# A change to a kernel

A Trainium2 kernel in raw Bass. Each change is traced through the code before it is run; then its result is given, and at the end why.

## The inputs

From the reference program:

~~~python
D_MODEL = 1024
BATCH = 1
SEQ = 256
DEPTH = 2
D_MIX = D_MODEL
N_MIXERS = 4
D_GROUP = D_MIX // N_MIXERS
HEADS_PER_MIXER = 4
HEAD_DIM = D_GROUP // HEADS_PER_MIXER
POOL_WINDOWS = (2, 4, 8, 16)
CONV_WIDTH = 3
CHUNK = 128
D_FF = 2816
D_IN = D_GROUP * 7
SPLITS = tuple(D_GROUP * i for i in (1, 2, 3, 4, 5, 6))
ALPHA = (2 * DEPTH) ** 0.25
BETA = (8 * DEPTH) ** -0.25
LN_EPS = 1e-5
kernel_name = "hybrid_headgroup_fourier_pool_conv_gmlp_encoder"
_drawn_inputs = setup_inputs
def setup_inputs(seed: int = 0) -> dict:
    key = jax.random.key(seed)
    ks = jax.random.split(key, 24)
    L = DEPTH
    def nrm(k, shape, scale):
        return jax.random.normal(k, shape, jnp.float32) * scale
    return {
        "x": nrm(ks[0], (BATCH, SEQ, D_MODEL), 1.0),
        "ffn1_w_gate": nrm(ks[1], (L, D_MODEL, D_FF), D_MODEL ** -0.5),
        "ffn1_w_up": nrm(ks[2], (L, D_MODEL, D_FF), D_MODEL ** -0.5),
        "ffn1_w_down": nrm(ks[3], (L, D_FF, D_MODEL), BETA * D_FF ** -0.5),
        "ln1_g": 1.0 + nrm(ks[4], (L, D_MODEL), 0.05),
        "ln1_b": nrm(ks[5], (L, D_MODEL), 0.02),
        "mix_w_in": nrm(ks[6], (L, D_MODEL, D_IN), D_MODEL ** -0.5),
        "pool_w": nrm(ks[7], (L, HEADS_PER_MIXER, HEAD_DIM, HEAD_DIM), HEAD_DIM ** -0.5),
        "pool_scale": 1.0 + nrm(ks[8], (L, D_GROUP), 0.1),
        "conv_w": nrm(ks[9], (L, CONV_WIDTH, D_GROUP), CONV_WIDTH ** -0.5),
        "gmlp_ln_g": 1.0 + nrm(ks[10], (L, D_GROUP), 0.05),
        "gmlp_ln_b": nrm(ks[11], (L, D_GROUP), 0.02),
        "gmlp_w_s": nrm(ks[12], (L, HEADS_PER_MIXER, CHUNK, CHUNK), CHUNK ** -0.5),
        "gmlp_b_s": 1.0 + nrm(ks[13], (L, HEADS_PER_MIXER, CHUNK), 0.02),
        "mix_w_out": nrm(ks[14], (L, D_MIX, D_MODEL), BETA * D_MIX ** -0.5),
        "ln2_g": 1.0 + nrm(ks[15], (L, D_MODEL), 0.05),
        "ln2_b": nrm(ks[16], (L, D_MODEL), 0.02),
        "ffn2_w_gate": nrm(ks[17], (L, D_MODEL, D_FF), D_MODEL ** -0.5),
        "ffn2_w_up": nrm(ks[18], (L, D_MODEL, D_FF), D_MODEL ** -0.5),
        "ffn2_w_down": nrm(ks[19], (L, D_FF, D_MODEL), BETA * D_FF ** -0.5),
        "ln3_g": 1.0 + nrm(ks[20], (L, D_MODEL), 0.05),
        "ln3_b": nrm(ks[21], (L, D_MODEL), 0.02),
    }
def setup_inputs(seed=0):
    import zlib
    import numpy as np
    out = dict(_drawn_inputs(seed))
    spreads = {}
    factors = {'pool_scale': 10.966, 'gmlp_ln_g': 17.499, 'gmlp_ln_b': 43.366, 'gmlp_b_s': 22.001}
    for name, (base, spread) in spreads.items():
        noise = np.random.default_rng([zlib.crc32(name.encode()), seed]).standard_normal(out[name].shape)
        drawn = base * np.exp(spread * noise) if base else spread * noise
        out[name] = __import__('jax').numpy.asarray(drawn.astype(out[name].dtype))
    for name, factor in factors.items():
        out[name] = (out[name] * factor).astype(out[name].dtype)
    return out
~~~

## The kernel

This version passes the check below. Parts that the changes do not touch are left out, as marked.

~~~python
from contextlib import ExitStack
import numpy as np
import concourse.bass as bass
from concourse import mybir
ALU = mybir.AluOpType
ACT = mybir.ActivationFunctionType
F32 = mybir.dt.float32
F32R = mybir.dt.float32r
P = 128
LAYERS = 2
SEQ = 256
D = 1024
DFF = 2816
GROUP = 256
HEADS = 4
HEAD = GROUP // HEADS
# ... lines 17 to 19 left out
LN_EPS = 1e-5
TT = SEQ // P
KT = D // P
HALF = D // 2
CT = GROUP // P
CHUNKS = DFF // P
W = 1024
MIX_PAIRS = 8
MIX_SINGLES = 6
PAIRS = 2 * CHUNKS + MIX_PAIRS
SINGLES = 2 * CHUNKS + MIX_SINGLES
FFN_PAIR0 = (0, CHUNKS + MIX_PAIRS)
FFN_SINGLE0 = (0, CHUNKS + MIX_SINGLES)
MIX_PAIR0 = CHUNKS
MIX_SINGLE0 = CHUNKS
LAST_SINGLE = (CHUNKS - 1, CHUNKS + MIX_SINGLES - 1, SINGLES - 1)
STAGES = 3
LN_COUNTS = 6
MIX_COUNTS = 21
def build(nc, x, ffn_pairs, ffn_singles, mix_pairs, mix_singles, ln_params, v_params, gate_bias,
          pool_w, small, spatial_w, ident_c, dft_channels, dft_tokens, pool_matrix, out):
    with ExitStack() as ctx:
        def sb(name, shape, dt=F32):
            return ctx.enter_context(nc.sbuf_tensor(name, shape, dt))
        def sem(name):
            return ctx.enter_context(nc.semaphore(name))
        raw_pair = sb("raw_pair", [P, 2, 2 * W])
        raw_single = sb("raw_single", [P, 2, W])
        hi_pair = sb("hi_pair", [P, 2, 2, W], F32R)
        lo_pair = sb("lo_pair", [P, 2, 2, W], F32R)
        hi_single = sb("hi_single", [P, 2, W], F32R)
        lo_single = sb("lo_single", [P, 2, W], F32R)
        x_tok = sb("x_tok", [P, TT, D])
        xT_hi = sb("xT_hi", [P, KT, SEQ], F32R)
        xT_lo = sb("xT_lo", [P, KT, SEQ], F32R)
        res = sb("res", [P, D])
        res_hi = sb("res_hi", [P, TT, D], F32R)
        res_lo = sb("res_lo", [P, TT, D], F32R)
        silu_g = sb("silu_g", [P, 2, SEQ])
        hid = sb("hid", [P, 2, SEQ])
        hid_hi = sb("hid_hi", [P, 2, SEQ], F32R)
# ... lines 61 to 69 stand in the diff
        bias_s = sb("bias_s", [P, CT, CHUNK])
        pool_bd = sb("pool_bd", [P, CT, P])
        chan = sb("chan", [P, 4 * CT])
        ws = sb("ws", [P, HEADS, CHUNK])
        ident = sb("ident", [P, P])
# ... lines 75 to 82 left out
        v_mid = sb("v_mid", [P, GROUP])
# ... lines 84 to 86 left out
        conv = sb("conv", [P, SEQ])
        mixed = sb("mixed", [P, CT, SEQ])
        y_full = sb("y_full", [P, CT, SEQ])
        yT_hi = sb("yT_hi", [P, KT, SEQ], F32R)
# ... lines 91 to 97 stand in the diff
        pair_used, single_used = sem("pair_used"), sem("single_used")
        x_landed = [sem(f"x_landed{t}") for t in range(TT)]
        x_ready = sem("x_ready")
        transposed = sem("transposed")
        xT_hi_ready, xT_lo_ready = sem("xT_hi_ready"), sem("xT_lo_ready")
        res_step, res_ready = sem("res_step"), sem("res_ready")
        silu_ready, hid_step, hid_ready = sem("silu_ready"), sem("hid_step"), sem("hid_ready")
        acc_done = sem("acc_done")
        ln_step, var_ready, std_ready = sem("ln_step"), sem("var_ready"), sem("std_ready")
        const_landed, ident_landed = sem("const_landed"), sem("ident_landed")
        ident_ready, bd_zeroed, pad_zeroed = sem("ident_ready"), sem("bd_zeroed"), sem("pad_zeroed")
        params_landed = sem("params_landed")
        mix_step = sem("mix_step")
        p_ready, aT_ready, y1_ready = sem("p_ready"), sem("aT_ready"), sem("y1_ready")
        v_var_ready, v_std_ready, v_ready = sem("v_var_ready"), sem("v_std_ready"), sem("v_ready")
        c_ready, z_ready = sem("c_ready"), sem("z_ready")
        dft1_done, pool_done, dft2_done = sem("dft1_done"), sem("pool_done"), sem("dft2_done")
        pooled_ready, pool_w_done, scaled_ready = sem("pooled_ready"), sem("pool_w_done"), sem("scaled_ready")
        spatial_done, mixed_ready = sem("spatial_done"), sem("mixed_ready")
        ya_hi_ready, ya_ready, yb_ready = sem("ya_hi_ready"), sem("ya_ready"), sem("yb_ready")
        yc_ready, yd_ready = sem("yc_ready"), sem("yd_ready")
        stored = sem("stored")
        dve_passed, pool_passed = sem("dve_passed"), sem("pool_passed")
        FREE_PAIR_TILES = 4
        FREE_SINGLES = 2
        PARAM_LOADS = 9
        CONST_LOADS = 3
        def pair_tiles(l, n, i=0):
            return (2 * PAIRS) * l + 2 * n + 4 * i
        def singles(l, n, i=0):
            return SINGLES * l + n + 2 * i
        def pair_loads(l, n, i=0):
            return (PAIRS // 2) * l + n // 2 + i
        def single_loads(l, n, i=0):
            return (SINGLES // 2) * l + n // 2 + i
        block = ctx.enter_context(nc.Block())
# ... lines 134 to 141 stand in the diff
            def ffn_pair(l, f, j, i=0):
                load_pair(l, FFN_PAIR0[f] + j, ffn_pairs[f, (l * CHUNKS + j) + 2 * i], i)
            def ffn_single(l, f, j, i=0):
                load_single(l, FFN_SINGLE0[f] + j, ffn_singles[f, (l * CHUNKS + j) + 2 * i], i)
            def mix_pair(l, g):
                load_pair(l, MIX_PAIR0 + g, mix_pairs[l * MIX_PAIRS + g])
            def mix_single(l, g):
                load_single(l, MIX_SINGLE0 + g, mix_singles[l * MIX_SINGLES + g])
            for t in range(TT):
                sp.dma_start(x_tok[:, t, :], x[t * P:(t + 1) * P, :]).then_inc(x_landed[t], 16)
# ... lines 152 to 185 left out
        def _(pool):
# ... lines 187 to 193 left out
            def residual(l, s):
                scale = ALPHA if s == 1 else 2 * ALPHA
                for t in range(TT):
                    n = TT * STAGES * l + TT * s + t
                    pool.wait_ge(x_ready, 2 * n + 2)
                    if t > 0:
                        pool.wait_ge(res_ready, n)
                    nc.gpsimd.sem_inc(pool_passed, 1)
                    nc.gpsimd.tensor_scalar(res[:, :], x_tok[:, t, :], scale, 0.0, ALU.mult, ALU.add)\
                        .then_inc(res_step, 1)
                    pool.wait_ge(res_step, 2 * n + 1)
                    nc.gpsimd.sem_inc(pool_passed, 1)
                    nc.gpsimd.tensor_scalar(res_hi[:, t, :], res[:, :], 1.0, 0.0, ALU.mult, ALU.add)\
                        .then_inc(res_step, 1)
                    pool.wait_ge(res_step, 2 * n + 2)
                    nc.gpsimd.tensor_tensor(res_lo[:, t, :], res[:, :], res_hi[:, t, :].bitcast(F32),
                                            ALU.subtract).then_inc(res_ready, 1)
            with pool.Fori(0, LAYERS) as l:
                residual(l, 0)
                pool.dma_start(ln[:, :, :], ln_params[l].partition_broadcast(P)).then_inc(params_landed, 16)
                pool.dma_start(vln[:, :, :], v_params[l].partition_broadcast(P)).then_inc(params_landed, 16)
                for hh in range(2):
                    at = slice(hh * HEAD, (hh + 1) * HEAD)
                    pool.dma_start(bias_s[at, :, :], gate_bias[l, hh].partition_broadcast(HEAD))\
                        .then_inc(params_landed, 16)
                    pool.dma_start(pool_bd[at, :, at], pool_w[l, hh]).then_inc(params_landed, 16)
                pool.dma_start(chan[:, :], small[l]).then_inc(params_landed, 16)
                pool.dma_start(ws[:, 0:2, :], spatial_w[l, :, 0:2, :]).then_inc(params_landed, 16)
                pool.dma_start(ws[:, 2:4, :], spatial_w[l, :, 2:4, :]).then_inc(params_landed, 16)
                residual(l, 1)
                residual(l, 2)
        @block.scalar
        def _(act):
# ... lines 227 to 234 stand in the diff
            def hi_of_single(l, n, i=0):
# ... lines 236 to 253 stand in the diff
                    .then_inc(silu_ready, 1)
            def ffn(l, f, after_20, after_21):
                def step(j, i=0):
                    silu(l, f, j, i)
                    hi_of_pair(l, FFN_PAIR0[f] + j + 2, i)
                    hi_of_single(l, FFN_SINGLE0[f] + j + 1, i)
                step(0)
                with act.Fori(0, 9) as i:
                    step(1, i)
                    step(2, i)
                step(19)
                silu(l, f, 20)
                after_20()
                silu(l, f, 21)
                after_21()
# ... lines 269 to 277 stand in the diff
                def mix_single(g):
                    hi_of_single(l, MIX_SINGLE0 + g)
                def into_mixer_20():
                    mix_pair(0)
# ... lines 282 to 293 stand in the diff
                for t in range(TT):
                    act.wait_ge(pair_used, pair_tiles(l, MIX_PAIR0 + 2) + FREE_PAIR_TILES)
# ... lines 296 to 302 stand in the diff
                act.wait_ge(pair_used, pair_tiles(l, MIX_PAIR0 + 4) + FREE_PAIR_TILES)
                copy(c_gate[:, :], work[:, 1, 0:SEQ]).then_inc(c_ready, 1)
                mix_pair(5)
                for t in range(TT):
                    act.wait_ge(dft1_done, TT * l + t + 1)
                    copy(y1[:, t, :], acc[:, TT + t, :]).then_inc(y1_ready, 1)
                mix_single(2)
                act.wait_ge(pair_used, pair_tiles(l, MIX_PAIR0 + 5) + FREE_PAIR_TILES)
                act.wait_ge(z_ready, CT * l + 1)
                copy(c_gate[:, :], work[:, 3, 0:SEQ]).then_inc(c_ready, 1)
# ... lines 313 to 318 left out
                copy(yT_hi[:, 0:2, :], acc[:, 1, :].rearrange("p (c n) -> p c n", c=CT))\
                    .then_inc(ya_hi_ready, 1)
                mix_pair(7)
                act.wait_ge(pool_w_done, l + 1)
                act.wait_ge(yc_ready, CT * l + CT)
                for c in range(CT):
                    nc.scalar.activation(y_full[:, c, :], work[:, 3, c * SEQ:(c + 1) * SEQ], ACT.Copy,
                                         scale=chan[:, c:c + 1]).then_inc(scaled_ready, 1)
                mix_single(4)
# ... lines 328 to 342 stand in the diff
                        .then_inc(lo_pair_ready, 1)
            def lo_of_single(l, n, i=0):
                dve.wait_ge(hi_single_ready, singles(l, n, i) + 1)
# ... lines 346 to 393 stand in the diff
                dve.wait_ge(silu_ready, n + 1)
                b = j % 2
                up = work[:, 2 * b + 1, 0:SEQ]
                nc.vector.tensor_tensor(hid[:, b, :], silu_g[:, b, :], up, ALU.mult).then_inc(hid_step, 1)
                dve.wait_ge(hid_step, 2 * n + 1)
                nc.vector.tensor_copy(hid_hi[:, b, :], hid[:, b, :]).then_inc(hid_step, 1)
# ... lines 400 to 406 stand in the diff
                    lo_of_single(l, FFN_SINGLE0[f] + j + 1, i)
                step(0)
                with dve.Fori(0, 9) as i:
                    step(1, i)
                    step(2, i)
# ... lines 412 to 417 stand in the diff
            nc.vector.sem_inc(lo_single_ready, FREE_SINGLES)
            for t in range(TT):
                dve.wait_ge(x_landed[t], 16)
# ... lines 421 to 429 stand in the diff
                def mix_single(g):
                    lo_of_single(l, MIX_SINGLE0 + g)
# ... lines 432 to 450 stand in the diff
                dve.wait_ge(pair_used, pair_tiles(l, MIX_PAIR0 + 2) + FREE_PAIR_TILES)
                for t in range(TT):
                    dve.wait_ge(p_ready, TT * l + t + 1)
# ... lines 454 to 465 stand in the diff
                def conv_group(c, h_at, b_at):
                    dve.wait_ge(c_ready, CT * l + c + 1)
                    nc.vector.tensor_tensor(z_pad[:, 1:SEQ + 1], c_gate[:, :], h_at, ALU.mult).then_inc(z_ready, 1)
# ... lines 469 to 471 left out
                    chain(nc.vector.tensor_scalar(conv[:, :], z_pad[:, 0:SEQ], w(0), None, ALU.mult))
                    for k in (1, 2):
                        chain(nc.vector.scalar_tensor_tensor(conv[:, :], z_pad[:, k:k + SEQ], w(k), conv[:, :],
                                                             ALU.mult, ALU.add))
                    dve.wait_ge(single_used, singles(l, MIX_SINGLE0 + c) + 1 + FREE_SINGLES)
                    chain(nc.vector.tensor_tensor(y_full[:, c, :], conv[:, :], b_at, ALU.mult))
                    chain(nc.vector.tensor_copy(yT_hi[:, 4 + c, :], y_full[:, c, :]))
                    nc.vector.tensor_tensor(yT_lo[:, 4 + c, :], y_full[:, c, :], yT_hi[:, 4 + c, :].bitcast(F32),
                                            ALU.subtract).then_inc(yc_ready, 1)
# ... lines 481 to 486 left out
                for c in range(CT):
                    last = nc.vector.tensor_tensor(
# ... lines 489 to 494 left out
                nc.vector.tensor_tensor(yT_lo[:, 0:2, :], acc[:, 1, :].rearrange("p (c n) -> p c n", c=CT),
                                        yT_hi[:, 0:2, :].bitcast(F32), ALU.subtract).then_inc(ya_ready, 1)
# ... lines 497 to 499 left out
                nc.vector.tensor_tensor(yT_lo[:, 2:4, :], y_full[:, :, :], yT_hi[:, 2:4, :].bitcast(F32),
                                        ALU.subtract).then_inc(yb_ready, 1)
                mix_single(4)
                dve.wait_ge(pair_used, pair_tiles(l, MIX_PAIR0 + 6) + FREE_PAIR_TILES)
                dve.wait_ge(mixed_ready, CT * (l + 1))
                dve.wait_ge(yb_ready, l + 1)
                chain(nc.vector.tensor_tensor(y_full[:, :, :], mixed[:, :, :],
                                              work[:, 1, :].rearrange("p (c n) -> p c n", c=CT), ALU.mult))
                chain(nc.vector.tensor_copy(yT_hi[:, 6:8, :], y_full[:, :, :]))
                nc.vector.tensor_tensor(yT_lo[:, 6:8, :], y_full[:, :, :], yT_hi[:, 6:8, :].bitcast(F32),
                                        ALU.subtract).then_inc(yd_ready, 1)
                assert count[0] == MIX_COUNTS, count
# ... lines 512 to 539 stand in the diff
                    for h in range(2):
                        cols = slice(h * HALF, (h + 1) * HALF)
                        nc.tensor.matmul(acc[:, 2 * t + h, :], ident_r[:, :], res_hi[:, t, cols],
                                         start=True, stop=False)
                        nc.tensor.matmul(acc[:, 2 * t + h, :], ident_r[:, :], res_lo[:, t, cols],
                                         start=False, stop=False)
            def channels_major(l, n, a, dst, i=0):
                pe.wait_ge(lo_pair_ready, pair_tiles(l, n, i) + a + 1 + FREE_PAIR_TILES)
                for k in range(KT):
                    at = slice(k * P, (k + 1) * P)
                    last = exact(dst, hi_pair[:, n % 2, a, at], lo_pair[:, n % 2, a, at],
# ... lines 551 to 606 stand in the diff
                    n = MIX_SINGLE0 + c
                    pe.wait_ge(lo_single_ready, singles(l, n) + 1 + FREE_SINGLES)
                    for k in range(KT):
                        at = slice(k * P, (k + 1) * P)
                        last = exact(work[:, 2, c * SEQ:(c + 1) * SEQ], hi_single[:, n % 2, at],
                                     lo_single[:, n % 2, at], xT_hi[:, k, :], xT_lo[:, k, :],
                                     k == 0, k == KT - 1)
                    last.then_inc(single_used, 1)
                channels_major(l, MIX_PAIR0 + 3, 0, work[:, 1, 0:SEQ])
# ... lines 616 to 619 left out
                for t in range(TT):
                    for c in range(CT):
                        last = nc.tensor.matmul(acc[:, TT + t, c * 2 * P:(c + 1) * 2 * P],
                                                aT[:, c, t * P:(t + 1) * P], dft_ch[:, :], start=True, stop=True)
                    last.then_inc(dft1_done, 1)
# ... lines 625 to 629 left out
                for g in range(HEADS):
                    dst = work[(g % 2) * HEAD:(g % 2 + 1) * HEAD, 0, (g // 2) * SEQ:(g // 2 + 1) * SEQ]
                    for t in range(TT):
                        last = nc.tensor.matmul(dst, p_tok[:, t, g * HEAD:(g + 1) * HEAD], pool_m[:, g, t, :],
# ... lines 634 to 637 left out
                for g in range(HEADS):
                    for t in range(TT):
                        col = (g // 2) * SEQ + t * P
                        dst = acc[(g % 2) * HEAD:(g % 2 + 1) * HEAD, 0, col:col + P]
                        last = nc.tensor.matmul(dst, v_tok[:, t, g * HEAD:(g + 1) * HEAD], ws[:, g, :],
# ... lines 643 to 645 left out
                for c in range(CT):
                    for t in range(TT):
                        for part in range(2):
                            col = c * 2 * P + part * P
                            last = nc.tensor.matmul(acc[:, 1, c * SEQ:(c + 1) * SEQ], y1[:, t, col:col + P],
                                                    dft_tok[:, part, t, :], start=(t == 0 and part == 0),
                                                    stop=(t == TT - 1 and part == 1))
                last.then_inc(dft2_done, 1)
# ... lines 654 to 658 left out
                for c in range(CT):
                    last = nc.tensor.matmul(work[:, 3, c * SEQ:(c + 1) * SEQ], pool_bd[:, c, :],
                                            pooled[:, c, :], start=True, stop=True)
                last.then_inc(pool_w_done, 1)
                pe.wait_ge(mixed_ready, CT * (l + 1))
                pe.wait_ge(ya_ready, l + 1)
                residual(l, 1)
                def out_pair(g, k0):
# ... lines 667 to 689 stand in the diff
    ang = 2 * np.pi * np.outer(n, n) / HEAD
    ch = np.zeros((P, 2, 2, HEAD))
    for hh in range(2):
# ... lines 693 to 759 left out
~~~

## The check

Each version is built for the chip and then run in the instruction-level simulator with its race detector on. The run must end, and the outputs must be finite and agree with the reference within bounds. A version can fail by a data race, a semaphore race, a deadlock, NaN or inf, wrong values, a read of memory that it has not written, or a refusal by the build. The simulator fills memory that was never written with NaN and refuses most reads of bytes that still belong to an earlier tile.

## Change 1, to the kernel above

~~~diff
--- before.py
+++ after.py
@@ -61,9 +61,9 @@
         hid_lo = sb("hid_lo", [P, 2, SEQ], F32R)
         centred = sb("centred", [P, 2, HALF])
         stats = sb("stats", [P, 2, 6])
-        mean_var = sb("mean_var", [P, 2])
-        var_eps = sb("var_eps", [P, 1])
-        std = sb("std", [P, 1])
+        mean_var = sb("mean_var", [P, TT, 2])
+        var_eps = sb("var_eps", [P, TT])
+        std = sb("std", [P, TT])
         rstd = sb("rstd", [P, 1])
         ln = sb("ln", [P, 2 * STAGES, D])
         vln = sb("vln", [P, 2, GROUP])
@@ -91,7 +91,7 @@
         yT_lo = sb("yT_lo", [P, KT, SEQ], F32R)
         acc = ctx.enter_context(nc.psum_tensor("acc", [P, 2 * TT, HALF], F32))
         work = ctx.enter_context(nc.psum_tensor("work", [P, 4, HALF], F32))
-        pair_landed = [sem(f"pair_landed{i}") for i in range(2)]
+        pair_landed = [[sem(f"pair_landed{i}{a}") for a in range(2)] for i in range(2)]
         single_landed = [sem(f"single_landed{i}") for i in range(2)]
         hi_pair_ready, hi_single_ready = sem("hi_pair_ready"), sem("hi_single_ready")
         lo_pair_ready, lo_single_ready = sem("lo_pair_ready"), sem("lo_single_ready")
@@ -134,8 +134,10 @@
         @block.sync
         def _(sp):
             def load_pair(l, n, src, i=0):
-                sp.wait_ge(lo_pair_ready, pair_tiles(l, n, i) - 2 + FREE_PAIR_TILES)
-                sp.dma_start(raw_pair[:, n % 2, :], src).then_inc(pair_landed[n % 2], 16)
+                for a in range(2):
+                    sp.wait_ge(lo_pair_ready, pair_tiles(l, n, i) - 3 + a + FREE_PAIR_TILES)
+                    sp.dma_start(raw_pair[:, n % 2, a * W:(a + 1) * W], src[:, a * W:(a + 1) * W])\
+                        .then_inc(pair_landed[n % 2][a], 16)
             def load_single(l, n, src, i=0):
                 sp.wait_ge(lo_single_ready, singles(l, n, i) - 1 + FREE_SINGLES)
                 sp.dma_start(raw_single[:, n % 2, :], src).then_inc(single_landed[n % 2], 16)
@@ -227,8 +229,8 @@
             def copy(dst, src):
                 return nc.scalar.activation(dst, src, ACT.Copy)
             def hi_of_pair(l, n, i=0):
-                act.wait_ge(pair_landed[n % 2], 16 * pair_loads(l, n, i) + 16)
                 for a in range(2):
+                    act.wait_ge(pair_landed[n % 2][a], 16 * pair_loads(l, n, i) + 16)
                     act.wait_ge(pair_used, pair_tiles(l, n, i) - 3 + a + FREE_PAIR_TILES)
                     copy(hi_pair[:, n % 2, a, :], raw_pair[:, n % 2, a * W:(a + 1) * W])\
                         .then_inc(hi_pair_ready, 1)
@@ -236,18 +238,20 @@
                 act.wait_ge(single_landed[n % 2], 16 * single_loads(l, n, i) + 16)
                 act.wait_ge(single_used, singles(l, n, i) - 1 + FREE_SINGLES)
                 copy(hi_single[:, n % 2, :], raw_single[:, n % 2, :]).then_inc(hi_single_ready, 1)
-            def spread(l, s):
-                for t in range(TT):
-                    for h in range(2):
-                        n = 2 * TT * STAGES * l + 2 * TT * s + 2 * t + h
-                        act.wait_ge(transposed, n + 1)
-                        copy(xT_hi[:, 4 * h:4 * h + 4, t * P:(t + 1) * P],
-                             work[:, 2 * t + h, :].rearrange("p (k n) -> p k n", k=4)).then_inc(xT_hi_ready, 1)
-            def norm(l, s):
-                for t in range(TT):
-                    n = TT * STAGES * l + TT * s + t
-                    act.wait_ge(var_ready, n + 1)
-                    nc.scalar.activation(std[:, :], var_eps[:, :], ACT.Sqrt).then_inc(std_ready, 1)
+            def spread(l, s, t):
+                for h in range(2):
+                    n = 2 * TT * STAGES * l + 2 * TT * s + 2 * t + h
+                    act.wait_ge(transposed, n + 1)
+                    copy(xT_hi[:, 4 * h:4 * h + 4, t * P:(t + 1) * P],
+                         acc[:, 2 * t + h, :].rearrange("p (k n) -> p k n", k=4)).then_inc(xT_hi_ready, 1)
+            def deviation(l, s, t):
+                act.wait_ge(var_ready, TT * STAGES * l + TT * s + t + 1)
+                nc.scalar.activation(std[:, t:t + 1], var_eps[:, t:t + 1], ACT.Sqrt).then_inc(std_ready, 1)
+            def between_stages(l, s):
+                deviation(l, s, 0)
+                spread(l, s + 1, 0)
+                deviation(l, s, 1)
+                spread(l, s + 1, 1)
             def silu(l, f, j, i=0):
                 act.wait_ge(pair_used, pair_tiles(l, FFN_PAIR0[f] + j, i) + 1 + FREE_PAIR_TILES)
                 nc.scalar.activation(silu_g[:, j % 2, :], work[:, 2 * (j % 2), 0:SEQ], ACT.Silu)\
@@ -269,9 +273,10 @@
             act.wait_ge(ident_landed, 16)
             copy(ident_r[:, :], ident[:, :]).then_inc(ident_ready, 1)
             with act.Fori(0, LAYERS) as l:
-                spread(l, 0)
+                spread(l, 0, 0)
                 hi_of_pair(l, 0)
                 hi_of_pair(l, 1)
+                spread(l, 0, 1)
                 hi_of_single(l, 0)
                 def mix_pair(g):
                     hi_of_pair(l, MIX_PAIR0 + g)
@@ -282,12 +287,11 @@
                     hi_of_single(l, CHUNKS - 1)
                 def into_mixer_21():
                     mix_pair(1)
-                    mix_single(0)
                 def to_end_20():
                     hi_of_single(l, FFN_SINGLE0[1] + CHUNKS - 1)
                 ffn(l, 0, into_mixer_20, into_mixer_21)
-                norm(l, 0)
-                spread(l, 1)
+                between_stages(l, 0)
+                mix_single(0)
                 mix_single(1)
                 mix_pair(2)
                 mix_pair(3)
@@ -296,7 +300,8 @@
                     copy(p_tok[:, t, :], acc[:, t, 0:GROUP]).then_inc(p_ready, 1)
                 for t in range(TT):
                     act.wait_ge(v_var_ready, TT * l + t + 1)
-                    nc.scalar.activation(std[:, :], var_eps[:, :], ACT.Sqrt).then_inc(v_std_ready, 1)
+                    nc.scalar.activation(std[:, t:t + 1], var_eps[:, t:t + 1], ACT.Sqrt)\
+                        .then_inc(v_std_ready, 1)
                 act.wait_ge(pair_used, pair_tiles(l, MIX_PAIR0 + 3) + FREE_PAIR_TILES)
                 copy(aT[:, :, :], work[:, 0, :].rearrange("p (c n) -> p c n", c=CT)).then_inc(aT_ready, 1)
                 mix_pair(4)
@@ -328,15 +333,15 @@
                 mix_single(5)
                 hi_of_pair(l, FFN_PAIR0[1])
                 hi_of_pair(l, FFN_PAIR0[1] + 1)
+                between_stages(l, 1)
                 hi_of_single(l, FFN_SINGLE0[1])
-                norm(l, 1)
-                spread(l, 2)
                 ffn(l, 1, to_end_20, lambda: None)
-                norm(l, 2)
+                for t in range(TT):
+                    deviation(l, 2, t)
         @block.vector
         def _(dve):
-            def lo_of_pair(l, n, i=0):
-                for a in range(2):
+            def lo_of_pair(l, n, i=0, tiles=(0, 1)):
+                for a in tiles:
                     dve.wait_ge(hi_pair_ready, pair_tiles(l, n, i) + a + 1)
                     nc.vector.tensor_tensor(lo_pair[:, n % 2, a, :], raw_pair[:, n % 2, a * W:(a + 1) * W],
                                             hi_pair[:, n % 2, a, :].bitcast(F32), ALU.subtract)\
@@ -346,48 +351,54 @@
                 nc.vector.tensor_tensor(lo_single[:, n % 2, :], raw_single[:, n % 2, :],
                                         hi_single[:, n % 2, :].bitcast(F32), ALU.subtract)\
                     .then_inc(lo_single_ready, 1)
-            def spread(l, s):
-                for t in range(TT):
-                    for h in range(2):
-                        n = 2 * TT * STAGES * l + 2 * TT * s + 2 * t + h
-                        dve.wait_ge(xT_hi_ready, n + 1)
-                        at = (slice(None), slice(4 * h, 4 * h + 4), slice(t * P, (t + 1) * P))
-                        nc.vector.tensor_tensor(xT_lo[at],
-                                                work[:, 2 * t + h, :].rearrange("p (k n) -> p k n", k=4),
-                                                xT_hi[at].bitcast(F32), ALU.subtract).then_inc(xT_lo_ready, 1)
-            def norm(l, s):
-                eps = LN_EPS if s == 1 else 4 * LN_EPS
-                for t in range(TT):
-                    n = TT * STAGES * l + TT * s + t
-                    step = LN_COUNTS * n
-                    if t == 0:
-                        dve.wait_ge(acc_done, STAGES * l + s + 1)
-                    else:
-                        dve.wait_ge(single_used, singles(l, LAST_SINGLE[s]) + 1 + FREE_SINGLES)
-                    for h in range(2):
-                        nc.vector.bn_stats(stats[:, h, :], acc[:, 2 * t + h, :]).then_inc(ln_step, 1)
-                    dve.wait_ge(ln_step, step + 2)
-                    nc.vector.sem_inc(dve_passed, 1)
-                    nc.vector.bn_aggr(mean_var[:, :], stats[:, :, :].rearrange("p a b -> p (a b)"))\
+            def spread(l, s, t):
+                for h in range(2):
+                    dve.wait_ge(xT_hi_ready, 2 * TT * STAGES * l + 2 * TT * s + 2 * t + h + 1)
+                    at = (slice(None), slice(4 * h, 4 * h + 4), slice(t * P, (t + 1) * P))
+                    nc.vector.tensor_tensor(xT_lo[at],
+                                            acc[:, 2 * t + h, :].rearrange("p (k n) -> p k n", k=4),
+                                            xT_hi[at].bitcast(F32), ALU.subtract).then_inc(xT_lo_ready, 1)
+            def norm_stats(l, s, t):
+                step = LN_COUNTS * (TT * STAGES * l + TT * s + t)
+                if t == 0:
+                    dve.wait_ge(acc_done, STAGES * l + s + 1)
+                else:
+                    dve.wait_ge(single_used, singles(l, LAST_SINGLE[s]) + 1 + FREE_SINGLES)
+                for h in range(2):
+                    nc.vector.bn_stats(stats[:, h, :], acc[:, 2 * t + h, :]).then_inc(ln_step, 1)
+                dve.wait_ge(ln_step, step + 2)
+                nc.vector.sem_inc(dve_passed, 1)
+                nc.vector.bn_aggr(mean_var[:, t, :], stats[:, :, :].rearrange("p a b -> p (a b)"))\
+                    .then_inc(ln_step, 1)
+                dve.wait_ge(ln_step, step + 3)
+                nc.vector.tensor_scalar_add(var_eps[:, t:t + 1], mean_var[:, t, 1:2],
+                                            LN_EPS if s == 1 else 4 * LN_EPS).then_inc(var_ready, 1)
+            def norm_apply(l, s, t):
+                n = TT * STAGES * l + TT * s + t
+                step = LN_COUNTS * n
+                if s == 0 and t == 0:
+                    dve.wait_ge(params_landed, 16 * PARAM_LOADS * (l + 1))
+                for h in range(2):
+                    cols = slice(h * HALF, (h + 1) * HALF)
+                    nc.vector.scalar_tensor_tensor(centred[:, h, :], acc[:, 2 * t + h, :], mean_var[:, t, 0:1],
+                                                   ln[:, 2 * s, cols], ALU.subtract, ALU.mult)\
                         .then_inc(ln_step, 1)
-                    dve.wait_ge(ln_step, step + 3)
-                    nc.vector.tensor_scalar_add(var_eps[:, :], mean_var[:, 1:2], eps).then_inc(var_ready, 1)
-                    if s == 0 and t == 0:
-                        dve.wait_ge(params_landed, 16 * PARAM_LOADS * (l + 1))
-                    for h in range(2):
-                        cols = slice(h * HALF, (h + 1) * HALF)
-                        nc.vector.scalar_tensor_tensor(centred[:, h, :], acc[:, 2 * t + h, :], mean_var[:, 0:1],
-                                                       ln[:, 2 * s, cols], ALU.subtract, ALU.mult)\
-                            .then_inc(ln_step, 1)
-                        if h == 0:
-                            dve.wait_ge(std_ready, n + 1)
-                            nc.vector.reciprocal(rstd[:, :], std[:, :]).then_inc(ln_step, 1)
-                    for h in range(2):
-                        cols = slice(h * HALF, (h + 1) * HALF)
-                        dve.wait_ge(ln_step, step + 6)
-                        nc.vector.scalar_tensor_tensor(x_tok[:, t, cols], centred[:, h, :], rstd[:, :],
-                                                       ln[:, 2 * s + 1, cols], ALU.mult, ALU.add)\
-                            .then_inc(x_ready, 1)
+                    if h == 0:
+                        dve.wait_ge(std_ready, n + 1)
+                        nc.vector.reciprocal(rstd[:, :], std[:, t:t + 1]).then_inc(ln_step, 1)
+                for h in range(2):
+                    cols = slice(h * HALF, (h + 1) * HALF)
+                    dve.wait_ge(ln_step, step + 6)
+                    nc.vector.scalar_tensor_tensor(x_tok[:, t, cols], centred[:, h, :], rstd[:, :],
+                                                   ln[:, 2 * s + 1, cols], ALU.mult, ALU.add)\
+                        .then_inc(x_ready, 1)
+            def between_stages(l, s):
+                norm_stats(l, s, 0)
+                norm_apply(l, s, 0)
+                norm_stats(l, s, 1)
+                spread(l, s + 1, 0)
+                norm_apply(l, s, 1)
+                spread(l, s + 1, 1)
             def hidden(l, f, j, i=0):
                 n = 2 * CHUNKS * l + CHUNKS * f + j + 2 * i
                 dve.wait_ge(pair_used, pair_tiles(l, FFN_PAIR0[f] + j, i) + 2 + FREE_PAIR_TILES)
@@ -400,7 +411,7 @@
                 dve.wait_ge(hid_step, 2 * n + 2)
                 nc.vector.tensor_tensor(hid_lo[:, b, :], hid[:, b, :], hid_hi[:, b, :].bitcast(F32),
                                         ALU.subtract).then_inc(hid_ready, 1)
-            def ffn(l, f, after_20, after_21):
+            def ffn(l, f, after_20, before_21, after_21):
                 def step(j, i=0):
                     hidden(l, f, j, i)
                     lo_of_pair(l, FFN_PAIR0[f] + j + 2, i)
@@ -412,6 +423,7 @@
                 step(19)
                 hidden(l, f, 20)
                 after_20()
+                before_21()
                 hidden(l, f, 21)
                 after_21()
             nc.vector.sem_inc(lo_pair_ready, FREE_PAIR_TILES)
@@ -421,9 +433,10 @@
                 nc.vector.sem_inc(x_ready, 2)
             dve.wait_ge(pad_zeroed, 1)
             with dve.Fori(0, LAYERS) as l:
-                spread(l, 0)
+                spread(l, 0, 0)
                 lo_of_pair(l, 0)
                 lo_of_pair(l, 1)
+                spread(l, 0, 1)
                 lo_of_single(l, 0)
                 def mix_pair(g):
                     lo_of_pair(l, MIX_PAIR0 + g)
@@ -432,19 +445,20 @@
                 def into_mixer_20():
                     mix_pair(0)
                     lo_of_single(l, CHUNKS - 1)
+                def before_21():
+                    lo_of_pair(l, MIX_PAIR0 + 1, tiles=(0,))
                 def into_mixer_21():
-                    mix_pair(1)
-                    mix_single(0)
+                    lo_of_pair(l, MIX_PAIR0 + 1, tiles=(1,))
                 def to_end_20():
                     lo_of_single(l, FFN_SINGLE0[1] + CHUNKS - 1)
-                ffn(l, 0, into_mixer_20, into_mixer_21)
-                norm(l, 0)
-                spread(l, 1)
+                ffn(l, 0, into_mixer_20, before_21, into_mixer_21)
+                between_stages(l, 0)
                 count = [0]
                 def chain(ins):
                     count[0] += 1
                     ins.then_inc(mix_step, 1)
                     dve.wait_ge(mix_step, MIX_COUNTS * l + count[0])
+                mix_single(0)
                 mix_single(1)
                 mix_pair(2)
                 mix_pair(3)
@@ -454,12 +468,13 @@
                     v = acc[:, t, GROUP:2 * GROUP]
                     chain(nc.vector.bn_stats(stats[:, 0, :], v))
                     nc.vector.sem_inc(dve_passed, 1)
-                    chain(nc.vector.bn_aggr(mean_var[:, :], stats[:, 0, :]))
-                    nc.vector.tensor_scalar_add(var_eps[:, :], mean_var[:, 1:2], LN_EPS).then_inc(v_var_ready, 1)
-                    chain(nc.vector.scalar_tensor_tensor(v_mid[:, :], v, mean_var[:, 0:1], vln[:, 0, :],
+                    chain(nc.vector.bn_aggr(mean_var[:, t, :], stats[:, 0, :]))
+                    nc.vector.tensor_scalar_add(var_eps[:, t:t + 1], mean_var[:, t, 1:2], LN_EPS)\
+                        .then_inc(v_var_ready, 1)
+                    chain(nc.vector.scalar_tensor_tensor(v_mid[:, :], v, mean_var[:, t, 0:1], vln[:, 0, :],
                                                          ALU.subtract, ALU.mult))
                     dve.wait_ge(v_std_ready, TT * l + t + 1)
-                    chain(nc.vector.reciprocal(rstd[:, :], std[:, :]))
+                    chain(nc.vector.reciprocal(rstd[:, :], std[:, t:t + 1]))
                     nc.vector.scalar_tensor_tensor(v_tok[:, t, :], v_mid[:, :], rstd[:, :], vln[:, 1, :],
                                                    ALU.mult, ALU.add).then_inc(v_ready, 1)
                 mix_pair(4)
@@ -512,28 +527,29 @@
                 mix_single(5)
                 lo_of_pair(l, FFN_PAIR0[1])
                 lo_of_pair(l, FFN_PAIR0[1] + 1)
+                between_stages(l, 1)
                 lo_of_single(l, FFN_SINGLE0[1])
-                norm(l, 1)
-                spread(l, 2)
-                ffn(l, 1, to_end_20, lambda: None)
-                norm(l, 2)
+                ffn(l, 1, to_end_20, lambda: None, lambda: None)
+                for t in range(TT):
+                    norm_stats(l, 2, t)
+                    norm_apply(l, 2, t)
         @block.tensor
         def _(pe):
             def exact(dst, w_hi, w_lo, m_hi, m_lo, first, last):
                 nc.tensor.matmul(dst, w_hi, m_hi, start=first, stop=False)
                 nc.tensor.matmul(dst, w_hi, m_lo, start=False, stop=False)
                 return nc.tensor.matmul(dst, w_lo, m_hi, start=False, stop=last)
-            def spread(l, s):
-                for t in range(TT):
-                    for h in range(2):
-                        n = 2 * TT * STAGES * l + 2 * TT * s + 2 * t + h
-                        pe.wait_ge(x_ready, n + 1)
-                        for k in range(4):
-                            col = h * HALF + k * P
-                            last = nc.tensor.transpose(work[:, 2 * t + h, k * P:(k + 1) * P],
-                                                       x_tok[:, t, col:col + P], ident[:, :])
-                        last.then_inc(transposed, 1)
-                pe.wait_ge(xT_lo_ready, 2 * TT * STAGES * l + 2 * TT * (s + 1))
+            def transpose_x(l, s, t):
+                for h in range(2):
+                    n = 2 * TT * STAGES * l + 2 * TT * s + 2 * t + h
+                    pe.wait_ge(x_ready, n + 1)
+                    for k in range(4):
+                        col = h * HALF + k * P
+                        last = nc.tensor.transpose(acc[:, 2 * t + h, k * P:(k + 1) * P],
+                                                   x_tok[:, t, col:col + P], ident[:, :])
+                    last.then_inc(transposed, 1)
+            def spread_done(l, s, t):
+                pe.wait_ge(xT_lo_ready, 2 * TT * STAGES * l + 2 * TT * s + 2 * (t + 1))
             def residual(l, s):
                 for t in range(TT):
                     pe.wait_ge(res_ready, TT * STAGES * l + TT * s + t + 1)
@@ -551,56 +567,93 @@
                                  xT_hi[:, k, :], xT_lo[:, k, :], k == 0, k == KT - 1)
                 last.then_inc(pair_used, 1)
             def gate_up(l, f, j, i=0):
-                channels_major(l, FFN_PAIR0[f] + j, 0, work[:, 2 * (j % 2), 0:SEQ], i)
-                channels_major(l, FFN_PAIR0[f] + j, 1, work[:, 2 * (j % 2) + 1, 0:SEQ], i)
-            def down(l, f, j, i=0, final=False):
+                for a in range(2):
+                    channels_major(l, FFN_PAIR0[f] + j, a, work[:, 2 * (j % 2) + a, 0:SEQ], i)
+            def half_tile(l, n, a, t, dst):
+                pe.wait_ge(lo_pair_ready, pair_tiles(l, n) + a + 1 + FREE_PAIR_TILES)
+                toks = slice(t * P, (t + 1) * P)
+                for k in range(KT):
+                    at = slice(k * P, (k + 1) * P)
+                    last = exact(dst[:, toks], hi_pair[:, n % 2, a, at], lo_pair[:, n % 2, a, at],
+                                 xT_hi[:, k, toks], xT_lo[:, k, toks], k == 0, k == KT - 1)
+                if t == TT - 1:
+                    last.then_inc(pair_used, 1)
+            def first_chunks(l, f):
+                s, tiles = 2 * f, [(j, a) for j in range(2) for a in range(2)]
+                transpose_x(l, s, 0)
+                spread_done(l, s, 0)
+                for t in range(TT):
+                    for j, a in tiles:
+                        if t == 0 and (j, a) == tiles[-1]:
+                            transpose_x(l, s, 1)
+                        half_tile(l, FFN_PAIR0[f] + j, a, t, work[:, 2 * j + a, 0:SEQ])
+                    if t == 0:
+                        spread_done(l, s, 1)
+            def down(l, f, j, i=0):
                 n = FFN_SINGLE0[f] + j
                 pe.wait_ge(lo_single_ready, singles(l, n, i) + 1 + FREE_SINGLES)
                 pe.wait_ge(hid_ready, 2 * CHUNKS * l + CHUNKS * f + j + 2 * i + 1)
-                to_output(n % 2, hid_hi[:, j % 2, :], hid_lo[:, j % 2, :], hi_single[:, n % 2, :],
-                          lo_single[:, n % 2, :], final).then_inc(single_used, 1)
-            def to_output(b, y_hi, y_lo, w_hi, w_lo, final):
-                for t in range(TT):
-                    toks = slice(t * P, (t + 1) * P)
-                    for h in range(2):
-                        cols = slice(h * HALF, (h + 1) * HALF)
-                        last = exact(acc[:, 2 * t + h, :], y_hi[:, toks], y_lo[:, toks], w_hi[:, cols],
-                                     w_lo[:, cols], False, final)
-                    if final and t == 0:
+                for t in range(TT):
+                    last = to_output(t, hid_hi[:, j % 2, :], hid_lo[:, j % 2, :], hi_single[:, n % 2, :],
+                                     lo_single[:, n % 2, :], False)
+                last.then_inc(single_used, 1)
+            def last_downs(l, f):
+                for t in range(TT):
+                    for j in (CHUNKS - 2, CHUNKS - 1):
+                        n = FFN_SINGLE0[f] + j
+                        if t == 0:
+                            pe.wait_ge(lo_single_ready, singles(l, n) + 1 + FREE_SINGLES)
+                            pe.wait_ge(hid_ready, 2 * CHUNKS * l + CHUNKS * f + j + 1)
+                        last = to_output(t, hid_hi[:, j % 2, :], hid_lo[:, j % 2, :], hi_single[:, n % 2, :],
+                                         lo_single[:, n % 2, :], j == CHUNKS - 1)
+                        if t == TT - 1:
+                            last.then_inc(single_used, 1)
+                    if t == 0:
                         last.then_inc(acc_done, 1)
+            def to_output(t, y_hi, y_lo, w_hi, w_lo, final):
+                toks = slice(t * P, (t + 1) * P)
+                for h in range(2):
+                    cols = slice(h * HALF, (h + 1) * HALF)
+                    last = exact(acc[:, 2 * t + h, :], y_hi[:, toks], y_lo[:, toks], w_hi[:, cols],
+                                 w_lo[:, cols], False, final)
                 return last
             def ffn(l, f):
-                s = 2 * f
-                gate_up(l, f, 0)
-                gate_up(l, f, 1)
-                residual(l, s)
+                first_chunks(l, f)
+                residual(l, 2 * f)
                 down(l, f, 0)
-                with pe.Fori(0, (CHUNKS - 2) // 2) as i:
+                with pe.Fori(0, (CHUNKS - 4) // 2) as i:
                     for j in (2, 3):
                         gate_up(l, f, j, i)
                         down(l, f, j - 1, i)
-                down(l, f, CHUNKS - 1, final=True)
+                gate_up(l, f, CHUNKS - 2)
+                down(l, f, CHUNKS - 3)
+                gate_up(l, f, CHUNKS - 1)
+                last_downs(l, f)
             nc.tensor.sem_inc(pair_used, FREE_PAIR_TILES)
             nc.tensor.sem_inc(single_used, FREE_SINGLES)
             pe.wait_ge(ident_landed, 16)
             pe.wait_ge(ident_ready, 1)
             with pe.Fori(0, LAYERS) as l:
-                spread(l, 0)
                 ffn(l, 0)
-                spread(l, 1)
-                for g in range(2):
-                    n = MIX_PAIR0 + g
-                    for a in range(2):
+                transpose_x(l, 1, 0)
+                spread_done(l, 1, 0)
+                for t in range(TT):
+                    toks = slice(t * P, (t + 1) * P)
+                    for g, a in ((0, 0), (0, 1), (1, 0), (1, 1)):
+                        if t == 0 and (g, a) == (1, 1):
+                            transpose_x(l, 1, 1)
+                        n = MIX_PAIR0 + g
                         pe.wait_ge(lo_pair_ready, pair_tiles(l, n) + a + 1 + FREE_PAIR_TILES)
-                        for t in range(TT):
-                            toks = slice(t * P, (t + 1) * P)
-                            for kk in range(2):
-                                k = 4 * g + 2 * a + kk
-                                at = slice(kk * HALF, (kk + 1) * HALF)
-                                last = exact(acc[:, t, :], xT_hi[:, k, toks], xT_lo[:, k, toks],
-                                             hi_pair[:, n % 2, a, at], lo_pair[:, n % 2, a, at],
-                                             k == 0, k == KT - 1)
-                        last.then_inc(pair_used, 1)
+                        for kk in range(2):
+                            k = 4 * g + 2 * a + kk
+                            at = slice(kk * HALF, (kk + 1) * HALF)
+                            last = exact(acc[:, t, :], xT_hi[:, k, toks], xT_lo[:, k, toks],
+                                         hi_pair[:, n % 2, a, at], lo_pair[:, n % 2, a, at],
+                                         k == 0, k == KT - 1)
+                        if t == TT - 1:
+                            last.then_inc(pair_used, 1)
+                    if t == 0:
+                        spread_done(l, 1, 1)
                 for c in range(CT):
                     channels_major(l, MIX_PAIR0 + 2, c, work[:, 0, c * SEQ:(c + 1) * SEQ])
                 def gate_b(c):
@@ -667,23 +720,30 @@
                     n = MIX_PAIR0 + g
                     for a in range(2):
                         pe.wait_ge(lo_pair_ready, pair_tiles(l, n) + a + 1 + FREE_PAIR_TILES)
-                        to_output(0, yT_hi[:, k0 + a, :], yT_lo[:, k0 + a, :], hi_pair[:, n % 2, a, :],
-                                  lo_pair[:, n % 2, a, :], False).then_inc(pair_used, 1)
-                def out_single(g, k, final=False):
+                        for t in range(TT):
+                            last = to_output(t, yT_hi[:, k0 + a, :], yT_lo[:, k0 + a, :],
+                                             hi_pair[:, n % 2, a, :], lo_pair[:, n % 2, a, :], False)
+                        last.then_inc(pair_used, 1)
+                def out_single(g, k, t, final=False):
                     n = MIX_SINGLE0 + g
                     pe.wait_ge(lo_single_ready, singles(l, n) + 1 + FREE_SINGLES)
-                    to_output(0, yT_hi[:, k, :], yT_lo[:, k, :], hi_single[:, n % 2, :],
-                              lo_single[:, n % 2, :], final).then_inc(single_used, 1)
+                    last = to_output(t, yT_hi[:, k, :], yT_lo[:, k, :], hi_single[:, n % 2, :],
+                                     lo_single[:, n % 2, :], final)
+                    if t == TT - 1:
+                        last.then_inc(single_used, 1)
+                    return last
                 out_pair(6, 0)
                 pe.wait_ge(yc_ready, CT * (l + 1))
-                out_single(2, 4)
-                out_single(3, 5)
+                for g, k in ((2, 4), (3, 5)):
+                    for t in range(TT):
+                        out_single(g, k, t)
                 pe.wait_ge(yb_ready, l + 1)
                 out_pair(7, 2)
                 pe.wait_ge(yd_ready, l + 1)
-                out_single(4, 6)
-                out_single(5, 7, final=True)
-                spread(l, 2)
+                out_single(4, 6, 0)
+                out_single(5, 7, 0, final=True).then_inc(acc_done, 1)
+                out_single(4, 6, 1)
+                out_single(5, 7, 1, final=True)
                 ffn(l, 1)
 def constants():
     n = np.arange(HEAD)
~~~

### Trace

**1. Hunks in order.**
- `mean_var`, `var_eps` and `std` gain a TT axis.
- `pair_landed` becomes 2x2 semaphores.
- `load_pair` becomes two half DMAs, and `hi_of_pair` waits per half.
- ACT `spread` and `norm` split into per-t `spread` and `deviation`, joined by `between_stages`. The transposed source moves from `work` to `acc`. `mix_single(0)` and `hi_of_single(l, FFN_SINGLE0[1])` move later.
- DVE gets `norm_stats`, `norm_apply`, per-t `spread`, and `before_21`, which takes tile 0 of pair MIX+1 before `hidden` 21. The v norm uses column t.
- PE gets `transpose_x` into `acc`, `spread_done`, `half_tile`, `first_chunks` and `last_downs`. `to_output` works per t, the FFN loop loses one trip, the mixer input loop becomes t-outer, and `out_single` works per t.

**2. Pair loads.** Waits are `pair_tiles - 3 + a + 4`.
- Pair 0 waits for 1 and 2, pair 1 for 3 and 4. The initial increment of 4 meets them all.
- Pair 2 (tiles 4, 5) waits for 5 and 6. Five means lo of tile 0 is done and six means tile 1, exactly the raw half each DMA overwrites. Lo follows hi through `hi_pair_ready`, so the ACT read is done too.
- Can two DMAs share a semaphore in flight? The next DMA on `[slot][a]` needs the previous half consumed, so at most one is in flight. `16 * pair_loads + 16` still counts one load per slot and half. The Trainium skill's rule of one semaphore per in-flight slot holds.

**3. End of FFN on PE.** The loop has (22-4)/2 = 9 trips.
- First trip: gate_up 2, down 1, gate_up 3, down 2. Middle trip i=4: gate_up 10, down 9, gate_up 11, down 10. Last trip: gate_up 18, down 17, gate_up 19, down 18.
- Then gate_up 20, down 19, gate_up 21, then downs 20 and 21. Every chunk appears once.
- Is a `work` bank overwritten before it is read? gate_up 20 writes banks 0/1 after down 18 waited `hid_ready` for 18; gate_up 21 follows down 19. The same order protects `silu_g` and `hid_hi`, since `silu` and `hidden` 20 and 21 wait on tiles issued after downs 18 and 19.

**4. Does `last_downs` deadlock?** Both singles must be resident before `single_used` counts either.
- Single 21 needs `single_used` >= 21-1+2 = 22, so 20 real uses (0 to 19). Down 19 gives that.
- Mix single 0 (n=22) needs single 20 used, which comes only at t=1. ACT asks for it after `between_stages(l, 0)`, as does DVE. Left in `after_21` it would have blocked `deviation`; it was moved.
- At f=1, single 28 needs 26 used, and it too is asked for after `between_stages(l, 1)`.

**5. `before_21`.** DVE waits for hi of pair 23 tile 0 before `hidden` 21.
- ACT reaches it after silu 21, which needs only gate 21 on PE. That needs lo of pair 21, made in DVE step 19.
- ACT's wait is 46-3+4 = 47, meaning 43 real tiles, gate 21 included. Tile 1 needs up 21. Neither needs hid 21, so no cycle forms.
- The sync order is left out. The old DVE order put pair 23's lo before mix single 0's lo, so a load waiting on the latter could not precede pair 23's load. No new cycle is shown. The same reasoning covers pair 31 and single 28.

**6. `between_stages` across engines.**
- DVE stats 0 waits `acc_done`, then ACT deviation 0, then apply 0 raises `x_ready`. PE finishes t=1 downs and transposes t=0.
- DVE stats 1 waits `single_used`; ACT spread 0, DVE spread 0, ACT deviation 1, DVE apply 1.
- PE meanwhile runs three tiles at t=0, then `transpose_x` t=1, then the fourth. Lo of both pairs was made before `between_stages`. ACT and DVE spread 1 follow, and `spread_done` 1 releases PE. It closes without a loop.
- At layer start, ACT and DVE do spread 0, pairs 0 and 1, spread 1. PE needs the first three tiles before transpose 1, and they are available.

**7. Counts.** `ln_step`: stats add 3 and apply adds 3. Apply 0 waits `step + 6` before stats 1 starts at `step` 6. `x_ready` starts at 4 and gains 4 per stage, so for l=1, s=0, t=1, h=1 the wait is 16, met by the last apply. `acc_done` has one increment per stage: `last_downs`, `out_single(5, 7, 0)`, `last_downs`.

**8. Is `acc` free for transposes?**
- Banks 2t and 2t+1 are last read by the centring ops. `x_ready` h=0 follows `ln_step` step+6, so both banks are free.
- ACT reads after `transposed`, DVE after `xT_hi_ready` for that bank.
- PE writes bank 0 in the mixer after `spread_done(l, 1, 0)`, bank 1 after `spread_done(l, 1, 1)`. In FFN stages `residual` comes after `spread_done` 1.
- Stats 1 reads banks 2/3 while PE transposes into 0/1: different banks, which do not collide per the Trainium skill's PSUM page. The group in `acc[:, 0, :]` is untouched by transposes in banks 2/3.

**9. Two starts in one bank.** `half_tile` t=0 writes columns 0:128 of a `work` bank and ends; t=1 starts again at 128:256. The Trainium skill's PSUM page says a start clears bits, not data, over the bank. The t=0 group is complete, so its values stand. Silu waits `pair_used`, raised only at t=1.

**10. Is `work` free at `first_chunks`?** For f=0 of layer 1, hid 20 and 21 were awaited. For f=1, PE waited `yc_ready`, `yb_ready` and `yd_ready`, and DVE raises `x_ready` for stage 2 later still. Banks 1, 2 and 3 are done; the bank 0 reader is in left-out lines, but `pooled` feeds a matmul PE has already run.

**11. `xT` halves.** ACT writes token columns 128:256 while PE may read 0:128 in the fourth tile. The bytes are disjoint. PE reads of the old columns 128:256 precede the transposes in PE order, and MATMULs complete in program order.

**12. Small buffers.** `std[:, t:t+1]` is rewritten only after `var_ready` or `v_var_ready`, which DVE raises after the earlier reciprocal was awaited. `var_eps` columns are rewritten after `std_ready` or `v_std_ready`. `stats` is reused after the aggregate was awaited. `mean_var[:, t, :]` is written before each read. The eps choice is unchanged. Growth is 16 bytes per partition; the total cannot be formed.

**13. Residual and `x_tok`.** Pool waits `2 * n + 2`, after both halves of tile t. It rewrites `res_hi[t]` only after PE's previous residual, which precedes `acc_done`. DVE rewrites `x_tok` after PE consumed `res_ready` and the transposes.

**14. Weighing.** No fault was found. The riskiest new access is the transpose into `acc[:, 2 * t + h, :]` while the norm is still running; `pe.wait_ge(x_ready, n + 1)` closes it, behind `dve.wait_ge(ln_step, step + 6)`. Remaining doubt is in the unseen sync order and the left-out mixer lines. The forecast is a pass.

Verdict before the run: it passes the check (chance of passing: 90 in 100).

### Result

The version passed the check.

## Why change 1 passed

A near version deadlocked:

~~~text
DeadlockException: Deadlock detected!
simulate(): machine quiescent with 42 timeline(s) still parked — deadlock:
  core 0 I-1391: parked on SemWait { wait: SyncWait { sync_type: semaphore, id: 116, ant_name: Some("xT_hi_ready"), wait_mode: sem_ge_reg, wait_value: None, wait_reg: Some("DVE_tmp_1388") }, receive_overhead_ns: 7 }
  core 0 I-2306: parked on SemWait { wait: SyncWait { sync_type: semaphore, id: 108, ant_name: Some("lo_pair_ready"), wait_mode: sem_ge_reg, wait_value: None, wait_reg: Some("PE_tmp_2303") }, receive_overhead_ns: 29 }
~~~

From that version to this one:

~~~diff
--- before.py
+++ after.py
@@ -276,6 +276,6 @@
                 spread(l, 0, 0)
                 hi_of_pair(l, 0)
+                hi_of_pair(l, 1)
                 spread(l, 0, 1)
-                hi_of_pair(l, 1)
                 hi_of_single(l, 0)
                 def mix_pair(g):
@@ -436,6 +436,6 @@
                 spread(l, 0, 0)
                 lo_of_pair(l, 0)
+                lo_of_pair(l, 1)
                 spread(l, 0, 1)
-                lo_of_pair(l, 1)
                 lo_of_single(l, 0)
                 def mix_pair(g):
~~~

The easiest place to break is the start of each layer. `first_chunks` puts `transpose_x(l, s, 1)` before the fourth tile, so three tiles, the third from pair 1, must finish at t=0 before PE transposes token tile 1.

Both ACT and DVE handle pair 1 before that spread: `hi_of_pair(l, 1)` and `lo_of_pair(l, 1)` stand ahead of `spread(l, 0, 1)`.

The near version swaps those lines in both engines. In layer 0, PE's third tile then waits for `lo_pair_ready` 2 + 0 + 1 + 4 = 7, while 4 initial plus 2 from pair 0 give 6. DVE waits in `spread(l, 0, 1)` for `xT_hi_ready` 3 and has 2. ACT waits for `transposed` 3, which only the transpose behind PE's blocked tile can raise. The message names the DVE and PE waits. It prints neither values nor layer, so layer 0 is likely, and ACT's part comes from the code.

The deciding rule comes from the code: each engine meets its waits in program order, so pair 1's first half must be produced before an engine waits on a transpose that PE issues after using that half.

The trace in hindsight. The forecast was right. Step 6 decided it: "PE needs the first three tiles before transpose 1, and they are available", from the order spread 0, pairs 0 and 1, spread 1.

Step 4 is false in "Left in `after_21` it would have blocked `deviation`", offered under a deadlock question. ACT would wait for `single_used` 23, the use of single 20. `last_downs` raises that at t=1 without needing `deviation`, so the ACT wait would only delay it (not run).

Steps 5 and 10 rested partly on left-out lines: the sync order and the `work` bank 0 reader. The result settles both for the simulator, not for the chip.

To carry over. When a transpose is moved between matmul tiles on PE, count the tiles in front of it and check that ACT and DVE produce all of those weight halves before they wait for that transpose.
